# A change to a kernel

A Trainium2 kernel in Tile. Each change is traced through the code before it is run; then its result is given, and at the end why.

## The inputs

From the reference program:

~~~python
D_MODEL = 1024
BATCH = 1
SEQ = 512
DEPTH = 1
POOL_WINDOWS = (2, 4, 8, 16)
POOL_GROUPS = len(POOL_WINDOWS)
POOL_WIDTH = D_MODEL
POOL_GROUP = POOL_WIDTH // POOL_GROUPS
SGU_CHUNK = 128
SGU_WIDTH = D_MODEL
SGU_HEADS = 8
SGU_HEAD_DIM = SGU_WIDTH // SGU_HEADS
N_BRANCHES = 2
IN_WIDTH = POOL_WIDTH + 2 * SGU_WIDTH + N_BRANCHES * D_MODEL
D_FF = 2816
CONV_WIDTH = 3
PLE_DIM = 256
EPS = 1e-6
kernel_name = "hybrid_pool_sgu_convffn_ple"
_drawn_inputs = setup_inputs
def setup_inputs(seed: int = 0) -> dict:
    key = jax.random.key(seed)
    ks = jax.random.split(key, 24)
    f32 = jnp.float32
    L, D = DEPTH, D_MODEL
    def nrm(k, shape, scale):
        return jax.random.normal(k, shape, f32) * scale
    def gain(k, shape):
        return 1.0 + 0.05 * jax.random.normal(k, shape, f32)
    return {
        "x": nrm(ks[0], (BATCH, SEQ, D), 1.0),
        "p": nrm(ks[1], (DEPTH, BATCH, SEQ, PLE_DIM), 1.0),
        "mix_norm": gain(ks[2], (L, D)),
        "w_in": nrm(ks[3], (L, D, IN_WIDTH), D ** -0.5),
        "w_pool": nrm(ks[4], (L, POOL_GROUPS, POOL_GROUP, POOL_GROUP), POOL_GROUP ** -0.5),
        "pool_scale": gain(ks[5], (L, POOL_WIDTH)),
        "sgu_norm": gain(ks[6], (L, SGU_WIDTH)),
        "w_spatial": nrm(ks[7], (L, SGU_HEADS, SGU_CHUNK, SGU_CHUNK), 0.5 * SGU_CHUNK ** -0.5),
        "b_spatial": gain(ks[8], (L, SGU_HEADS, SGU_CHUNK)),
        "w_branch_a": nrm(ks[9], (L, POOL_WIDTH, D), POOL_WIDTH ** -0.5),
        "w_branch_b": nrm(ks[10], (L, SGU_WIDTH, D), SGU_WIDTH ** -0.5),
        "w_out": nrm(ks[11], (L, D, D), D ** -0.5),
        "ffn_norm": gain(ks[12], (L, D)),
        "w_up": nrm(ks[13], (L, D, 2 * D_FF), D ** -0.5),
        "conv_w": nrm(ks[14], (L, CONV_WIDTH, 2 * D_FF), CONV_WIDTH ** -0.5),
        "conv_b": nrm(ks[15], (L, 2 * D_FF), 0.02),
        "w_down": nrm(ks[16], (L, D_FF, D), D_FF ** -0.5),
        "ple_norm": gain(ks[17], (L, D)),
        "w_ple_gate": nrm(ks[18], (L, D, D), D ** -0.5),
        "w_ple": nrm(ks[19], (L, PLE_DIM, D), PLE_DIM ** -0.5),
        "final_norm": gain(ks[20], (D,)),
    }
def setup_inputs(seed=0):
    import zlib
    import numpy as np
    out = dict(_drawn_inputs(seed))
    spreads = {}
    factors = {'sgu_norm': 22.593,
     'b_spatial': 3.796,
     'conv_b': 4.319,
     'ple_norm': 74.622,
     'pool_scale': 4.297,
     'ffn_norm': 3.277}
    for name, (base, spread) in spreads.items():
        noise = np.random.default_rng([zlib.crc32(name.encode()), seed]).standard_normal(out[name].shape)
        drawn = base * np.exp(spread * noise) if base else spread * noise
        out[name] = __import__('jax').numpy.asarray(drawn.astype(out[name].dtype))
    for name, factor in factors.items():
        out[name] = (out[name] * factor).astype(out[name].dtype)
    return out
~~~

## The kernel

This version passes the check below. Lines that stand in the diff are not repeated here, as marked.

~~~python
from contextlib import ExitStack
import concourse.bass as bass
import concourse.tile as tile
from concourse import mybir
from concourse.masks import make_identity
F32 = mybir.dt.float32
F32R = mybir.dt.float32r
AF = mybir.ActivationFunctionType
ALU = mybir.AluOpType
PSUM = bass.MemoryType.PSUM
P = 128
T = 512
H = T // 2
D = 1024
KD = D // P
NT = T // P
FF = 2816
KF = FF // P
HEADS = 8
WINDOWS = (2, 4, 8, 16)
PAD = 16
EPS = 1e-6
# ... lines 23 to 123 stand in the diff
        if scale is None:
            S.copy(b[:, 0, :], src)
            V.tensor_tensor(b[:, 1, :], src, b[:, 0, :].bitcast(F32), op=ALU.subtract)
        else:
# ... lines 128 to 133 stand in the diff
        return pr[:, c + i:c + i + 1]
    ones = const.tile([P, P], F32, name="ones")
    V.memset(ones, 1.0)
    ones_r = const.tile([P, P], F32R, name="ones_r")
    S.copy(ones_r, ones)
    wake = pst.tile([P, P], F32, tag="st", name="wake")
    for _ in range(WAKE):
        PE.matmul(wake, ones, ones, start=True, stop=True)
    ident = const.tile([P, P], F32, name="ident")
    make_identity(nc, ident)
    neghalf = const.tile([P, NT], F32, name="neghalf")
    V.memset(neghalf, -0.5)
    edge = const.tile([P, len(WINDOWS), PAD], F32, name="edge")
    for gi, w in enumerate(WINDOWS):
        for t in range(w - 1):
            G.memset(edge[:, gi, t:t + 1], float(w) / float(t + 1))
    def rstd_of(ss):
        ms = small.tile([P, NT], F32, tag="ms", name="ms")
        V.tensor_scalar(ms, ss, 1.0 / D, EPS, op0=ALU.mult, op1=ALU.add)
        r = small.tile([P, NT], F32, tag="rt", name="rt")
        G.tensor_tensor(r, ms, neghalf, op=ALU.pow)
        return r
    class Norm:
        def __init__(self):
            self.acc = None
        def add(self, x):
            if self.acc is None:
                self.acc = tmp.tile([P, T], F32, tag="acc", name="acc", bufs=2)
                S.activation(self.acc, x, AF.Square)
            else:
                sq = work("sq")
                S.activation(sq, x, AF.Square)
                V.tensor_tensor(self.acc, self.acc, sq, op=ALU.add)
        def token(self):
            ss = pst.tile([P, NT], F32, tag="st", name="ss")
            for b in range(NT):
                PE.matmul(ss[:, b:b + 1], self.acc[:, b * P:(b + 1) * P], ones[:, 0:1], start=True, stop=True)
# ... lines 171 to 327 stand in the diff
        S.activation(cc, z, AF.Identity, scale=col(C_CW, 3 * i + 2), bias=col(C_CB, i))
        V.scalar_tensor_tensor(cc[:, 1:], z[:, :T - 1], col(C_CW, 3 * i + 1), cc[:, 1:],
                               op0=ALU.mult, op1=ALU.add)
        V.scalar_tensor_tensor(cc[:, 2:], z[:, :T - 2], col(C_CW, 3 * i), cc[:, 2:],
                               op0=ALU.mult, op1=ALU.add)
        return cc
    h = []
    for i in range(KF):
        a = conv(2 * i)
        S.activation(a, a, AF.Gelu)
        b = conv(2 * i + 1)
        V.tensor_tensor(a, a, b, op=ALU.mult)
        h.append(split(a))
# ... lines 341 to 420 stand in the diff
    a = {k: np.asarray(v) for k, v in i.items()}
# ... lines 422 to 427 stand in the diff
    up = ft(a["w_up"][0])
    cw, cb = a["conv_w"][0], a["conv_b"][0]
    def pairs(z):
        return np.stack([z[:KF], z[KF:]], 1).reshape(z.shape)
    cwt = pairs(cw.T.reshape(2 * KF, P, 3)).transpose(1, 0, 2).reshape(P, -1)
    cbt = pairs(cb.reshape(2 * KF, P)).T
    par = np.concatenate([cols(a["mix_norm"][0]), cols(a["pool_scale"][0]), cols(a["sgu_norm"][0]),
                          cols(a["ffn_norm"][0]), cols(a["ple_norm"][0]), cwt, cbt], 1)
    o = {
        "xT": a["x"][0].T.reshape(KD, P, T),
        "pT": a["p"][0, 0].T.reshape(2, P, T),
# ... lines 439 to 457 stand in the diff
    return {k: np.ascontiguousarray(o[k]) for k in _ORDER}
def kernel(**inputs):
    import concourse.bacc as bacc
    from concourse.bass_utils import run_bass_kernel_spmd
    arrays = _layout(inputs)
    nc = bacc.Bacc("TRN2", target_bir_lowering=False, num_devices=1)
    args = [nc.dram_tensor(f"in_{n}", arrays[n].shape, F32, kind="ExternalInput").ap() for n in _ORDER]
    out = nc.dram_tensor("out", (NT, P, D), F32, kind="ExternalOutput").ap()
    with tile.TileContext(nc) as tc, ExitStack() as ctx:
        trunk(ctx, tc, *args, out)
    r = run_bass_kernel_spmd(nc, [{f"in_{n}": arrays[n] for n in _ORDER}], core_ids=[0])
    return r.results[0]["out"].reshape(1, T, D)
~~~

## The check

Each version is built for the chip and then run in the instruction-level simulator with its race detector on. The run must end, and the outputs must be finite and agree with the reference within bounds. A version can fail by a data race, a semaphore race, a deadlock, NaN or inf, wrong values, a read of memory that it has not written, or a refusal by the build. The simulator fills memory that was never written with NaN and refuses most reads of bytes that still belong to an earlier tile. Tile gives a tile its slot at its first write; tiles of one tag take their slots in the order in which the code first writes them, while other ready work may be reordered; a deadlock over slots is found when the kernel is built. The race detector takes semaphore waits and drains, with what follows from them, as order. Queue order serves between TensorE's matmuls and transposes, except in the row-tile case below; on another engine it does not order a compute instruction's write after an earlier compute instruction's read, whatever the distance. It also counts as data races, when nothing orders them, two engines on one PSUM bank and 32-partition quadrant, reads included; two matmuls from different row tiles of one tiling mode into one bank and quadrant; and two Pool instructions in which different Q7 cores both read or both write the same 16 partitions, the cores being counted from each operand's start partition. A wait on an engine's compute instruction covers its earlier compute instructions. Most reads of SBUF or PSUM bytes last written under another tensor's name are refused, padding included.

## Change 1, to the kernel above

~~~diff
--- before.py
+++ after.py
@@ -23,101 +23,126 @@
 CW = 1024
 AHEAD = 2
 WAKE = 9
+NBLK = 34
+WB = 4
+HK = KD // 2
+LOADS = 4
 C_MIX, C_POOL, C_SGU, C_FFN, C_PLE = (8 * i for i in range(5))
 C_CW = 40
 C_CB = C_CW + 3 * 2 * KF
 NPAR = C_CB + 2 * KF
-def trunk(ctx, tc, xT, pT, wsT, par, bsp, w_p0, w_p1, w_v, w_u, w_ga, w_gb, w_pl,
+def trunk(ctx, tc, xT, pT, wsT, par, bsp, w_u0, w_u1, w_v, w_ga, w_gb, w_p, w_pl,
           w_a, w_b, w_o, w_up, w_dn, w_g, w_ple, gfin, out):
     nc = tc.nc
     const = ctx.enter_context(tc.tile_pool(name="const", bufs=1))
-    wp = ctx.enter_context(tc.tile_pool(name="wp", bufs=3))
-    xp = ctx.enter_context(tc.tile_pool(name="xp", bufs=8))
-    xgp = ctx.enter_context(tc.tile_pool(name="xgp", bufs=8))
-    blk = ctx.enter_context(tc.tile_pool(name="blk", bufs=22))
+    wp = ctx.enter_context(tc.tile_pool(name="wp", bufs=WB))
+    blk = ctx.enter_context(tc.tile_pool(name="blk", bufs=NBLK))
     tmp = ctx.enter_context(tc.tile_pool(name="tmp", bufs=1))
     small = ctx.enter_context(tc.tile_pool(name="small", bufs=2))
-    ps = ctx.enter_context(tc.tile_pool(name="ps", bufs=7, space=PSUM))
     pst = ctx.enter_context(tc.tile_pool(name="pst", bufs=1, space=PSUM))
+    ps = ctx.enter_context(tc.tile_pool(name="ps", bufs=5, space=PSUM))
+    psb = ctx.enter_context(tc.tile_pool(name="psb", bufs=1, space=PSUM))
     V, S, G, PE = nc.vector, nc.scalar, nc.gpsimd, nc.tensor
-    def chunk(src, cols=CW, keep=False, first=False):
-        raw = wp.tile([P, CW], F32, tag="raw", name="raw", bufs=3)
-        pool, th, tl = (blk, "blk", "blk") if keep else (wp, "hi", "lo")
-        hi = pool.tile([P, CW], F32R, tag=th, name="whi")
-        lo = pool.tile([P, CW], F32R, tag=tl, name="wlo")
-        nc.sync.dma_start(raw[:, :cols], src)
+    def block(name, shape=(2, T), dtype=F32):
+        return blk.tile([P, *shape], dtype, tag="blk", name=name)
+    def parts(raw, cols=CW, first=False):
+        hi = wp.tile([P, CW], F32R, tag="hi", name="whi")
+        lo = wp.tile([P, CW], F32R, tag="lo", name="wlo")
         (V.tensor_copy if first else S.copy)(hi[:, :cols], raw[:, :cols])
         V.tensor_tensor(lo[:, :cols], raw[:, :cols], hi[:, :cols].bitcast(F32), op=ALU.subtract)
         return hi, lo
     todo = []
+    loaded = []
     ready = []
+    def load_raw(src):
+        raw = block("raw", (CW,))
+        n = src.shape[-1]
+        nc.sync.dma_start(raw[:, :n], src)
+        return raw
     def plan(src, cols=CW, **kw):
-        todo.append((src, cols, kw))
-    def take(ahead=AHEAD):
-        while todo and len(ready) <= ahead:
-            src, cols, kw = todo.pop(0)
-            ready.append(chunk(src, cols, **kw))
+        got = []
+        todo.append((lambda: got.append(load_raw(src)), lambda: parts(got[0], cols, **kw)))
+    def plan_seven(w):
+        raw = {}
+        def unit(need, dst, kk, add=None):
+            def load():
+                if need:
+                    raw[need, kk] = load_raw(w["abdc".index(need), kk])
+            def cut():
+                t = raw[dst, kk]
+                if add:
+                    V.tensor_tensor(t, t, raw[add, kk], op=ALU.add)
+                return parts(t)
+            todo.append((load, cut))
+        for need, dst, add in (("a", "a", None), ("b", "a", "b"), ("c", "a", "c"), (None, "b", "c"),
+                               ("d", "a", "d"), (None, "d", None), (None, "c", None)):
+            for kk in range(2):
+                unit(need, dst, kk, add)
+    def prepare(loads=LOADS):
+        while todo and len(loaded) < loads:
+            load, cut = todo.pop(0)
+            load()
+            loaded.append(cut)
+        ready.append(loaded.pop(0)())
+    def take(ahead=AHEAD, loads=LOADS):
+        while (todo or loaded) and len(ready) <= ahead:
+            prepare(loads)
         return ready.pop(0)
+    flat = "p k f -> p (k f)"
     for k in range(KD):
-        plan(w_p0[k], 4 * P, first=k > 0)
-    flat = "p k f -> p (k f)"
+        plan(w_u0[k], 4 * P, first=k > 0)
     for f in range(KD - 4):
-        plan(w_p1[f].rearrange(flat))
-    for fh in range(2):
-        for kp in range(KD // 2):
-            plan(w_v[fh, kp].rearrange(flat))
-    for g2 in range(2):
+        plan(w_u1[f].rearrange(flat))
+    plan_seven(w_v)
+    plan_seven(w_ga)
+    plan_seven(w_gb)
+    def plan_map(g2):
         plan(w_pl[g2].rearrange("p g k d -> p (g k d)"))
-    for f in range(KD):
-        plan(w_ga[f].rearrange(flat))
-        plan(w_a[f].rearrange(flat))
-    for f in range(KD):
-        plan(w_u[f].rearrange(flat))
-    for f in range(KD):
-        plan(w_gb[f].rearrange(flat))
-        plan(w_b[f].rearrange(flat))
+    for i in range(KD):
+        plan(w_p[i].rearrange(flat))
+        plan(w_b[i // 4, i % 4].rearrange(flat))
+        if i in (4, 7):
+            plan_map(i // 5)
+    for i in range(KD):
+        plan(w_a[i // 4, i % 4].rearrange(flat))
     for f in range(KD):
         plan(w_o[f].rearrange(flat))
     for i in range(2 * KF):
         plan(w_up[i].rearrange(flat))
     DK = [(k0, min(8, KF - k0)) for k0 in range(0, KF, 8)]
-    for f in range(KD):
+    ORDER = [f for k in range(HK) for f in (k, HK + k)]
+    def plan_down(f, k0, n):
+        plan(w_dn[f, :, k0:k0 + n, :].rearrange(flat), n * P)
+    for f in ORDER[:-2]:
         for k0, n in DK:
-            plan(w_dn[f, :, k0:k0 + n, :].rearrange(flat), n * P)
+            plan_down(f, k0, n)
+    for k0, n in DK:
+        for f in ORDER[-2:]:
+            plan_down(f, k0, n)
     for k in range(2):
         plan(w_ple[k])
-    for k in range(KD):
-        plan(w_g[k], keep=True)
-    def mm3(o, w, a, first, last):
+    plan_seven(w_g)
+    def mm3(o, w, a, first, last, **kw):
         (wh, wl), (ah, al) = w, a
-        PE.matmul(o, wh, ah, start=first, stop=False)
-        PE.matmul(o, wh, al, start=False, stop=False)
-        PE.matmul(o, wl, ah, start=False, stop=last)
+        PE.matmul(o, wh, ah, start=first, stop=False, **kw)
+        PE.matmul(o, wh, al, start=False, stop=False, **kw)
+        PE.matmul(o, wl, ah, start=False, stop=last, **kw)
     def wslice(c, j, n=P):
         return c[0][:, j * n:(j + 1) * n], c[1][:, j * n:(j + 1) * n]
     def act(b, sl=slice(None)):
         return b[:, 0, sl], b[:, 1, sl]
     def work(name):
-        return tmp.tile([P, T], F32, tag="work", name=name, bufs=8)
-    def padded(name):
-        t = tmp.tile([P, PAD + T], F32, tag="pad", name=name, bufs=4)
-        G.memset(t[:, :PAD], 0.0)
-        return t
+        return tmp.tile([P, T], F32, tag="work", name=name, bufs=14)
     def bank():
         return ps.tile([P, T], F32, tag="mm", name="mm")
-    def project(chunks, acts):
-        o = bank()
-        n = len(acts)
-        k = 0
-        for c, m in chunks:
-            for j in range(m):
-                mm3(o, wslice(c, j), act(acts[k]), k == 0, k == n - 1)
-                k += 1
+    def proj8(acts, o=None):
+        o = bank() if o is None else o
+        c = take()
+        for k in range(KD):
+            mm3(o, wslice(c, k), act(acts[k]), k == 0, k == KD - 1)
         return o
-    def proj8(acts):
-        return project([(take(), KD)], acts)
     def split(src, scale=None):
-        b = blk.tile([P, 2, T], F32R, tag="blk", name="blk")
+        b = block("blk", (2, T), F32R)
         split_into(b, src, scale)
         return b
     def split_into(b, src, scale=None):
@@ -128,6 +153,8 @@
             S.activation(b[:, 0, :], src, AF.Copy, scale=scale)
             V.scalar_tensor_tensor(b[:, 1, :], src, scale, b[:, 0, :].bitcast(F32),
                                    op0=ALU.mult, op1=ALU.subtract)
+    def later(t, src):
+        V.tensor_copy(t, src)
     pr = const.tile([P, NPAR], F32, name="pr")
     nc.scalar.dma_start(pr[:, :KD], par[:, :KD])
     def col(c, i):
@@ -171,157 +198,275 @@
             return rstd_of(ss)
         def row(self, r):
             rb = pst.tile([P, T], F32, tag="st", name="rb")
-            dh = tmp.tile([P, PAD + T], F32R, tag="pad", name="dh", bufs=4)
-            dl = tmp.tile([P, PAD + T], F32R, tag="pad", name="dl", bufs=4)
+            dh, dl = (tmp.tile([P, T], F32R, tag="work", name=n, bufs=14) for n in ("dh", "dl"))
             for b in range(NT):
                 c = slice(b * P, (b + 1) * P)
                 V.tensor_scalar_mul(dh[:, c], ident, r[:, b:b + 1])
                 V.scalar_tensor_tensor(dl[:, c], ident, r[:, b:b + 1], dh[:, c].bitcast(F32),
                                        op0=ALU.mult, op1=ALU.subtract)
-            PE.matmul(rb, ones_r, dh[:, :T], start=True, stop=False)
-            PE.matmul(rb, ones_r, dl[:, :T], start=False, stop=True)
-            return rb
-        def row_sb(self, r):
-            rb = self.row(r)
+            PE.matmul(rb, ones_r, dh, start=True, stop=False)
+            PE.matmul(rb, ones_r, dl, start=False, stop=True)
             R = tmp.tile([P, T], F32, tag="R", name="R")
             S.copy(R, rb)
             return R
+    seeded = [psb.tile([P, T], F32, tag=f"sd{n}", name="sd") for n in range(2)]
+    def combine(k, s1, s2, E):
+        d = work("d").rearrange("p (a t) -> p a t", a=2)
+        e = work("e").rearrange("p (a t) -> p a t", a=2)
+        E.tensor_tensor(d[:, 0], s1[:, H:], s2[:, H:], op=ALU.subtract)
+        E.tensor_tensor(d[:, 1], d[:, 0], s1[:, :H], op=ALU.subtract)
+        E.tensor_tensor(e[:, 0], s1[:, :H], s1[:, H:], op=ALU.subtract)
+        E.tensor_tensor(e[:, 1], s2[:, :H], d[:, 1], op=ALU.add)
+        o = []
+        for src in (d, e):
+            t = block("cmb", (2, 2, H), F32R)
+            S.copy(t[:, :, 0], src)
+            V.tensor_tensor(t[:, :, 1], src, t[:, :, 0].bitcast(F32), op=ALU.subtract)
+            o.append(t)
+        return o
+    class Operand:
+        def __init__(self, whole, cmb):
+            self.whole, self.cmb = whole, cmb
+        def get(self, c, k, j):
+            if c in ("A11", "A12", "A22"):
+                t, c0 = self.whole[k + (HK if c[2] == "2" else 0)], H if c[1] == "2" else 0
+            else:
+                i = ("D", "S2", "S3", "E").index(c)
+                t, c0 = self.cmb[k][i // 2][:, i % 2], 0
+            return act(t, slice(c0 + j * P, c0 + (j + 1) * P))
+    def seven(op, drain, fill=(), tail=False):
+        fill = list(fill)
+        def product(o, c, first=False):
+            for kk in range(2):
+                w = take()
+                for j in range(2):
+                    for k2 in range(2):
+                        k = 2 * kk + k2
+                        mm3(o[j], op.get(c, k, j), wslice(w, k2, T), first and k == 0, k == HK - 1, skip_group_check=True)
+                if fill:
+                    fill.pop(0)()
+        a, c = [bank() for _ in range(2)], [None] * 2
+        product(a, "A11", first=True)
+        for j in range(2):
+            S.copy(seeded[j], a[j])
+        c = [bank() for _ in range(2)]
+        product(c, "D", first=True)
+        product(seeded, "S2")
+        u = [[work("u") for _ in range(2)] for _ in range(2)]
+        for j in range(2):
+            S.copy(u[0][j], seeded[j])
+        product(seeded, "S3")
+        for j in range(2):
+            S.copy(u[1][j], seeded[j])
+        for j in range(2):
+            V.tensor_tensor(u[1][j], c[j], u[1][j], op=ALU.subtract)
+            drain(1, j, 1, u[1][j], 0)
+        product(seeded, "A22")
+        for j in range(2):
+            drain(1, j, 0, seeded[j], 0)
+        product(a, "A12")
+        for j in range(2):
+            drain(0, j, 0, a[j], 0)
+        if not tail:
+            product(c, "E")
+            for j in range(2):
+                V.tensor_tensor(u[0][j], c[j], u[0][j], op=ALU.subtract)
+                drain(0, j, 1, u[0][j], 0)
+        else:
+            ws = [take() for _ in range(2)]
+            for j, c0, n in ((0, 0, T), (1, 0, H), (1, H, H)):
+                sl = slice(c0, c0 + n)
+                for k in range(HK):
+                    w = [z[:, sl] for z in wslice(ws[k // 2], k % 2, T)]
+                    mm3(c[j][:, sl], op.get("E", k, j), w, False, k == HK - 1, skip_group_check=True)
+                V.tensor_tensor(u[0][j][:, sl], c[j][:, sl], u[0][j][:, sl], op=ALU.subtract)
+                drain(0, j, 1, u[0][j][:, sl], c0)
+        for f in fill:
+            f()
+    def by_token(acts, fh, banks, kps, between=None):
+        for kp in kps:
+            c = take()
+            for b in range(NT):
+                for kk in range(2):
+                    k = 2 * kp + kk
+                    mm3(banks[b], act(acts[k], slice(b * P, (b + 1) * P)), wslice(c, kk, T), k == 0, k == KD - 1)
+    x2 = []
     x = []
     xg = []
     nm = Norm()
-    pool_o = [bank() for _ in range(4)]
+    uo = [bank() for _ in range(4)]
     def load(k):
-        xt = xp.tile([P, T], F32, tag="x", name="x")
-        nc.sync.dma_start(xt, xT[k])
-        x.append(xt)
-    src, cols, kw = todo.pop(0)
-    ready.append(chunk(src, cols, **kw))
+        if k % 2 == 0:
+            x2.append(block("x"))
+        x.append(x2[-1][:, k % 2])
+        nc.sync.dma_start(x[k], xT[k])
+    prepare(1)
     load(0)
     for k in range(KD):
         if k + 1 < KD:
             load(k + 1)
-        xt = x[k]
-        b = xgp.tile([P, 2, T], F32R, tag="xg", name="xg")
-        split_into(b, xt, col(C_MIX, k))
-        c = take(1)
+        b = split(x[k], col(C_MIX, k))
+        c = take(1, 1)
         for f in range(4):
-            mm3(pool_o[f], wslice(c, f), act(b), k == 0, k == KD - 1)
+            mm3(uo[f], wslice(c, f), act(b), k == 0, k == KD - 1)
         if k:
             nm.add(x[k - 1])
         xg.append(b)
     nm.add(x[KD - 1])
     nc.scalar.dma_start(pr[:, KD:], par[:, KD:])
     r_tok = nm.token()
-    pool_o.append(proj8(xg))
-    R = nm.row_sb(r_tok)
-    pool_o.append(proj8(xg))
-    wsm = blk.tile([P, HEADS, P], F32, tag="blk", name="wsm")
-    V.tensor_copy(wsm[:, 0, :1], x[KD - 1][:, :1])
-    nc.scalar.dma_start(wsm, wsT)
-    G.affine_select(wsm, wsm, pattern=[[0, HEADS], [1, P]], compare_op=ALU.is_ge, fill=0.0,
-                    base=0, channel_multiplier=-1)
-    bB = blk.tile([P, HEADS, P], F32, tag="blk", name="bB")
-    V.tensor_copy(bB[:, 0, :1], x[KD - 1][:, :1])
-    nc.scalar.dma_start(bB, bsp.rearrange("(o h) t -> o h t", o=1).to_broadcast([P, HEADS, P]))
-    pooled = []
+    uo.append(proj8(xg))
+    R = nm.row(r_tok)
+    uo.append(proj8(xg, seeded[0]))
+    uo.append(proj8(xg, seeded[1]))
+    uu = [block("u") for _ in range(KD // 2)]
+    cmb = []
+    def half(z, f):
+        return z[f // 2][:, f % 2]
     for f in range(KD):
-        o = pool_o[f] if f < len(pool_o) else proj8(xg)
-        z = padded("z")
-        V.tensor_tensor(z[:, PAD:], o, R, op=ALU.mult)
-        gi = f // 2
-        w = WINDOWS[gi]
-        cur, d = z, 1
-        while d < w:
-            nxt = padded("win")
-            V.tensor_tensor(nxt[:, PAD:], cur[:, PAD:], cur[:, PAD - d:PAD + T - d], op=ALU.add)
-            cur, d = nxt, 2 * d
-        V.tensor_tensor(cur[:, PAD:PAD + w - 1], cur[:, PAD:PAD + w - 1], edge[:, gi, :w - 1], op=ALU.mult)
-        pd = work("pd")
-        V.scalar_tensor_tensor(pd, cur[:, PAD:], 1.0 / w, z[:, PAD:], op0=ALU.mult, op1=ALU.subtract)
-        pooled.append(split(pd))
-    vt = [blk.tile([P, D], F32, tag="blk", name="vt") for _ in range(NT)]
+        o = uo[f] if f < len(uo) else proj8(xg)
+        u = half(uu, f)
+        V.tensor_tensor(u, o, R, op=ALU.mult)
+        S.activation(u, u, AF.Gelu)
+        if f % 2:
+            k = f // 2
+            s = []
+            for i in (k, HK + k):
+                s.append(work("sx"))
+                S.activation(s[-1], x[i], AF.Copy, scale=col(C_MIX, i))
+            cmb.append(combine(k, *s, V))
+    X = Operand(xg, cmb)
+    vt = [block("vt") for _ in range(NT)]
     vss = small.tile([P, 2, NT], F32, tag="vss", name="vss")
-    for fh in range(2):
-        os_ = [bank() for _ in range(NT)]
-        for kp in range(KD // 2):
-            c = take()
-            for b in range(NT):
-                for kk in range(2):
-                    k = 2 * kp + kk
-                    mm3(os_[b], act(xg[k], slice(b * P, (b + 1) * P)), wslice(c, kk, T), k == 0, k == KD - 1)
-        for b in range(NT):
-            vv = vt[b][:, fh * T:(fh + 1) * T]
-            S.activation(vv, os_[b], AF.Gelu, scale=r_tok[:, b:b + 1])
-            sq = work("sqv")
-            S.activation(sq, vv, AF.Square, accum_out=vss[:, fh, b:b + 1])
+    def drain_v(th, j, fh, src, c0):
+        b = 2 * th + j
+        S.activation(vt[b][:, fh], src, AF.Gelu, scale=r_tok[:, b:b + 1])
+        sq = work("sqv")
+        S.activation(sq, vt[b][:, fh], AF.Square, accum_out=vss[:, fh, b:b + 1])
+    seven(X, drain_v)
     vs = small.tile([P, NT], F32, tag="vs", name="vs")
     V.tensor_tensor(vs, vss[:, 0, :], vss[:, 1, :], op=ALU.add)
     rv = rstd_of(vs)
     for b in range(NT):
         V.tensor_scalar_mul(vt[b], vt[b], rv[:, b:b + 1])
+    wsm = block("wsm", (HEADS, P))
+    bB = block("bB", (HEADS, P))
+    for t, src in ((wsm, wsT), (bB, bsp.rearrange("(o h) t -> o h t", o=1).to_broadcast([P, HEADS, P]))):
+        later(t[:, 0, :1], uu[-1][:, 1, :1])
+        nc.scalar.dma_start(t, src)
+    G.affine_select(wsm, wsm, pattern=[[0, HEADS], [1, P]], compare_op=ALU.is_ge, fill=0.0,
+                    base=0, channel_multiplier=-1)
+    def head(f):
+        mx = bank()
+        for n in range(NT):
+            PE.matmul(mx[:, n * P:(n + 1) * P], vt[n].rearrange("p a t -> p (a t)")[:, f * P:(f + 1) * P], wsm[:, f, :],
+                      start=True, stop=True)
+        t_ = work("mx")
+        bb = bB[:, f:f + 1, :].to_broadcast([P, NT, P])
+        by_chunk = "p (n t) -> p n t"
+        V.scalar_tensor_tensor(t_.rearrange(by_chunk, n=NT), mx.rearrange(by_chunk, n=NT), col(C_SGU, f), bb,
+                               op0=ALU.mult, op1=ALU.add)
+        u = half(uu, f)
+        V.tensor_tensor(u, u, t_, op=ALU.mult)
+    def gate(op, fill=()):
+        g = [None] * NT
+        def drain(th, j, fh, src, c0):
+            b = 2 * th + j
+            if g[b] is None:
+                g[b] = block("sg")
+            S.activation(g[b][:, fh], src, AF.Sigmoid, scale=r_tok[:, b:b + 1])
+        seven(op, drain, fill)
+        return g
+    def nothing():
+        pass
+    ga = gate(X, [nothing] * 3 + [(lambda f=f: head(f)) for f in range(HEADS)])
+    gb = gate(X)
+    def pool(f):
+        o = proj8(xg)
+        z = work("z")
+        V.tensor_tensor(z, o, R, op=ALU.mult)
+        gi = f // 2
+        w = WINDOWS[gi]
+        cur, d = z, 1
+        while d < w:
+            nxt = work("win")
+            G.tensor_copy(nxt[:, :d], cur[:, :d])
+            V.tensor_tensor(nxt[:, d:], cur[:, d:], cur[:, :T - d], op=ALU.add)
+            cur, d = nxt, 2 * d
+        V.tensor_tensor(cur[:, :w - 1], cur[:, :w - 1], edge[:, gi, :w - 1], op=ALU.mult)
+        pd = work("pd")
+        V.scalar_tensor_tensor(pd, cur, 1.0 / w, z, op0=ALU.mult, op1=ALU.subtract)
+        return split(pd)
+    su = [split(half(uu, f)) for f in range(KD)]
+    pooled = []
     yp = []
-    for g2 in range(2):
+    def group_maps(g2):
         c = take()
         for gg in range(2):
             g = 2 * g2 + gg
             for dt in range(2):
                 o = bank()
                 for k in range(2):
-                    j = (gg * 2 + k) * 2 + dt
-                    mm3(o, wslice(c, j), act(pooled[2 * g + k]), k == 0, k == 1)
+                    mm3(o, wslice(c, (gg * 2 + k) * 2 + dt), act(pooled[2 * g + k]), k == 0, k == 1)
                 yp.append(split(o, col(C_POOL, 2 * g + dt)))
-    def gate(Rb, acts):
-        o = proj8(acts)
-        gt = work("gt")
-        V.tensor_tensor(gt, o, Rb, op=ALU.mult)
-        S.activation(gt, gt, AF.Sigmoid)
-        return gt
-    A = [blk.tile([P, 2, T], F32, tag="blk", name="A") for _ in range(KD // 2)]
-    for f in range(KD):
-        gt = gate(R, xg)
-        o = proj8(yp)
-        V.tensor_tensor(A[f // 2][:, f % 2, :], o, gt, op=ALU.mult)
-    su = []
-    for f in range(KD):
-        o = proj8(xg)
-        u = work("u")
-        V.tensor_tensor(u, o, R, op=ALU.mult)
-        S.activation(u, u, AF.Gelu)
-        mx = bank()
-        for n in range(NT):
-            PE.matmul(mx[:, n * P:(n + 1) * P], vt[n][:, f * P:(f + 1) * P], wsm[:, f, :], start=True, stop=True)
-        t_ = work("mx")
-        bb = bB[:, f:f + 1, :].to_broadcast([P, NT, P])
-        by_chunk = "p (n t) -> p n t"
-        V.scalar_tensor_tensor(t_.rearrange(by_chunk, n=NT), mx.rearrange(by_chunk, n=NT), col(C_SGU, f), bb,
-                               op0=ALU.mult, op1=ALU.add)
-        V.tensor_tensor(u, u, t_, op=ALU.mult)
-        su.append(split(u))
+    for i in range(KD):
+        pooled.append(pool(i))
+        fh = i // 4
+        if i % 4 == 0:
+            banks = [bank(), bank(), *seeded]
+        by_token(su, fh, banks, [i % 4])
+        if i % 4 == 3:
+            for b in range(NT):
+                V.tensor_tensor(gb[b][:, fh], banks[b], gb[b][:, fh], op=ALU.mult)
+        if i in (4, 7):
+            group_maps(i // 5)
+    for fh in range(2):
+        banks = [bank() for _ in range(NT)] if fh == 0 else [bank(), *seeded, bank()]
+        by_token(yp, fh, banks, range(KD // 2))
+        for b in range(NT):
+            V.tensor_tensor(ga[b][:, fh], banks[b], ga[b][:, fh], op=ALU.mult)
+            V.tensor_tensor(ga[b][:, fh], ga[b][:, fh], gb[b][:, fh], op=ALU.add)
+    x2.clear()
+    x.clear()
+    for k in range(KD):
+        if k % 2 == 0:
+            x2.append(block("x"))
+        x.append(x2[-1][:, k % 2])
+        later(x[k][:, :1], ga[0][:, 0, :1])
+        nc.scalar.dma_start(x[k], xT[k])
     m = []
-    for f in range(KD):
-        gt = gate(R, xg)
-        o = proj8(su)
-        V.tensor_tensor(gt, o, gt, op=ALU.mult)
-        V.tensor_tensor(gt, gt, A[f // 2][:, f % 2, :], op=ALU.add)
-        m.append(split(gt))
+    def turn(fs):
+        for f in fs:
+            tp = bank()
+            for b in range(NT):
+                PE.transpose(tp[:, b * P:(b + 1) * P], ga[b][:, f // 4, f % 4 * P:(f % 4 + 1) * P], ident)
+            m.append(split(tp))
     def residual(f, o, cg, nm=None):
-        xn = x[f]
-        V.tensor_tensor(xn, o, xn, op=ALU.add)
-        b = xgp.tile([P, 2, T], F32R, tag="xg", name="xg")
-        split_into(b, xn, col(cg, f))
+        V.tensor_tensor(x[f], o, x[f], op=ALU.add)
+        b = split(x[f], col(cg, f))
         if nm is not None:
-            nm.add(xn)
+            nm.add(x[f])
         return b
     nm = Norm()
-    xg = [residual(f, proj8(m), C_FFN, nm) for f in range(KD)]
-    def up():
-        return proj8(xg)
-    up_o = [up()]
+    xg = []
+    turn(range(HK))
+    c = [take(), take()]
+    for f in range(2):
+        for k in range(HK):
+            mm3(seeded[f], wslice(c[f], k), act(m[k]), k == 0, False)
+    turn(range(HK, KD))
+    for f in range(2):
+        for k in range(HK, KD):
+            mm3(seeded[f], wslice(c[f], k), act(m[k]), False, k == KD - 1)
+        xg.append(residual(f, seeded[f], C_FFN, nm))
+    for f in range(2, KD):
+        xg.append(residual(f, proj8(m), C_FFN, nm))
+    up_o = [proj8(xg)]
     r_tok = nm.token()
-    up_o.append(up())
-    R = nm.row_sb(r_tok)
+    up_o.append(proj8(xg))
+    R = nm.row(r_tok)
     def conv(i):
-        o = up_o[i] if i < len(up_o) else up()
+        o = up_o[i] if i < len(up_o) else proj8(xg)
         z = work("up")
         V.tensor_tensor(z, o, R, op=ALU.mult)
         cc = work("cc")
@@ -341,80 +486,91 @@
     pp = []
     for k in range(2):
         pt = work("pt")
+        later(pt[:, :1], h[0][:, 0, :1].bitcast(F32))
         nc.scalar.dma_start(pt, pT[k])
-        ph, pl = (tmp.tile([P, PAD + T], F32R, tag="pad", name=n, bufs=4)[:, :T] for n in ("ph", "pl"))
-        S.copy(ph, pt)
-        V.tensor_tensor(pl, pt, ph.bitcast(F32), op=ALU.subtract)
-        pp.append((ph, pl))
-    xg2 = []
-    for f in range(KD):
-        ch = [(take(), n) for _, n in DK]
-        xg2.append(residual(f, project(ch, h), C_PLE))
-    ple = [blk.tile([P, D], F32, tag="blk", name="ple") for _ in range(NT)]
+        pp.append(act(split(pt)))
+    gB = block("gB", (D,))
+    later(gB[:, :1], h[0][:, 0, :1].bitcast(F32))
+    nc.scalar.dma_start(gB, gfin.rearrange("(o f) -> o f", o=1).to_broadcast([P, D]))
+    whole = [None] * KD
+    cmb = []
+    def down(fs):
+        os_ = [bank() for _ in fs]
+        for k0, n in DK:
+            for o in os_:
+                c = take()
+                for k in range(n):
+                    mm3(o, wslice(c, k), act(h[k0 + k]), k0 + k == 0, k0 + k == KF - 1)
+        for f, o in zip(fs, os_):
+            V.tensor_tensor(x[f], o, x[f], op=ALU.add)
+    def operands(k):
+        s = []
+        for i in (k, HK + k):
+            s.append(work("sx"))
+            S.activation(s[-1], x[i], AF.Copy, scale=col(C_PLE, i))
+            whole[i] = split(s[-1])
+        cmb.append(combine(k, *s, V))
+    for f in ORDER[:-2]:
+        down([f])
+        if f >= HK:
+            operands(f - HK)
+    down(ORDER[-2:])
+    operands(HK - 1)
+    ple = [block("ple") for _ in range(NT)]
     c = [take() for _ in range(2)]
-    wg = []
     for b in range(NT):
-        wg += [take(), take()]
         for fh in range(2):
             o = bank()
             for k in range(2):
-                pk = [z[:, b * P:(b + 1) * P] for z in pp[k]]
-                mm3(o, pk, wslice(c[k], fh, T), k == 0, k == 1)
-            S.copy(ple[b][:, fh * T:(fh + 1) * T], o)
-    gB = blk.tile([P, D], F32, tag="blk", name="gB")
-    nc.scalar.dma_start(gB, gfin.rearrange("(o f) -> o f", o=1).to_broadcast([P, D]))
+                mm3(o, [z[:, b * P:(b + 1) * P] for z in pp[k]], wslice(c[k], fh, T), k == 0, k == 1)
+            S.copy(ple[b][:, fh], o)
     def rstd_1(sums):
         ms = small.tile([P, 1], F32, tag="fms", name="fms")
         V.tensor_scalar(ms, sums[0], 1.0 / D, EPS, op0=ALU.mult, op1=ALU.add)
         for s in sums[1:]:
             V.scalar_tensor_tensor(ms, s, 1.0 / D, ms, op0=ALU.mult, op1=ALU.add)
-        r = small.tile([P, 1], F32, tag="fr", name="fr", bufs=4)
+        r = small.tile([P, 1], F32, tag="fr", name="fr", bufs=8)
         G.tensor_tensor(r, ms, neghalf[:, :1], op=ALU.pow)
         return r
+    xt = []
+    r_emb = []
     for b in range(NT):
         tok = slice(b * P, (b + 1) * P)
-        last = b == NT - 1
-        if last:
-            groups = [[(bank(), 0)], [(bank()[:, :H], T)], [(bank()[:, :H], T + H)]]
-        else:
-            groups = [[(bank(), 0), (bank(), T)]]
-        xt = []
+        xt.append(block("xt"))
         xss = small.tile([P, 2], F32, tag="xss", name="xss")
         for fh in range(2):
             tp = bank()
             for j in range(4):
                 PE.transpose(tp[:, j * P:(j + 1) * P], x[4 * fh + j][:, tok], ident)
-            t_ = work("xt")
-            S.copy(t_, tp)
-            S.activation(tp, t_, AF.Square, accum_out=xss[:, fh:fh + 1])
-            xt.append(t_)
-        r_emb = rstd_1([xss[:, 0:1], xss[:, 1:2]])
-        fss = small.tile([P, 3], F32, tag="fss", name="fss")
-        n = 0
-        for group in groups:
-            for k in range(KD):
-                for ob, c0 in group:
-                    w = [z[:, c0:c0 + ob.shape[-1]] for z in wg[k]]
-                    mm3(ob, act(xg2[k], tok), w, k == 0, k == KD - 1)
-            for ob, c0 in group:
-                m = ob.shape[-1]
-                pc = ple[b][:, c0:c0 + m]
-                xc = xt[c0 // T][:, c0 % T:c0 % T + m]
-                S.activation(ob, ob, AF.Sigmoid, scale=r_emb)
-                V.tensor_tensor(pc, ob, pc, op=ALU.mult)
-                V.tensor_tensor(xc, xc, pc, op=ALU.add)
-                S.activation(ob, xc, AF.Square, accum_out=fss[:, n:n + 1])
-                V.tensor_tensor(pc, xc, gB[:, c0:c0 + m], op=ALU.mult)
-                n += 1
-        r = rstd_1([fss[:, i:i + 1] for i in range(n)])
-        for c0 in range(0, D, T):
-            ot = ple[b][:, c0:c0 + T]
-            if c0 and last:
-                S.activation(ot, ot, AF.Copy, scale=r)
-            else:
-                V.tensor_scalar_mul(ot, ot, r)
-            nc.sync.dma_start(out[b, :, c0:c0 + T], ot)
-_ORDER = ["xT", "pT", "wsT", "par", "bsp", "w_p0", "w_p1", "w_v", "w_u", "w_ga", "w_gb", "w_pl",
+            S.copy(xt[b][:, fh], tp)
+            S.activation(tp, xt[b][:, fh], AF.Square, accum_out=xss[:, fh:fh + 1])
+        r_emb.append(rstd_1([xss[:, 0:1], xss[:, 1:2]]))
+    fss = [small.tile([P, 3], F32, tag="fss", name="fss", bufs=NT) for _ in range(NT)]
+    seen = [0] * NT
+    done = [0] * NT
+    def drain_g(th, j, fh, src, c0):
+        b = 2 * th + j
+        n = src.shape[-1]
+        pc = ple[b][:, fh, c0:c0 + n]
+        xc = xt[b][:, fh, c0:c0 + n]
+        S.activation(src, src, AF.Sigmoid, scale=r_emb[b])
+        V.tensor_tensor(pc, src, pc, op=ALU.mult)
+        V.tensor_tensor(xc, xc, pc, op=ALU.add)
+        S.activation(src, xc, AF.Square, accum_out=fss[b][:, seen[b]:seen[b] + 1])
+        V.tensor_tensor(pc, xc, gB[:, fh * T + c0:fh * T + c0 + n], op=ALU.mult)
+        seen[b] += 1
+        done[b] += n
+        if done[b] == D:
+            r = rstd_1([fss[b][:, i:i + 1] for i in range(seen[b])])
+            for g in range(2):
+                ot = ple[b][:, g]
+                if g and b == 1:
+                    S.activation(ot, ot, AF.Copy, scale=r)
+                else:
+                    V.tensor_scalar_mul(ot, ot, r)
+                nc.sync.dma_start(out[b, :, g * T:(g + 1) * T], ot)
+    seven(Operand(whole, cmb), drain_g, tail=True)
+_ORDER = ["xT", "pT", "wsT", "par", "bsp", "w_u0", "w_u1", "w_v", "w_ga", "w_gb", "w_p", "w_pl",
           "w_a", "w_b", "w_o", "w_up", "w_dn", "w_g", "w_ple", "gfin"]
 def _layout(i):
     import numpy as np
@@ -422,6 +578,11 @@
     def ft(w):
         K, F = w.shape
         return w.reshape(K // P, P, F // P, P).transpose(2, 1, 0, 3)
+    def th(w):
+        return w.reshape(KD // 2, 2, P, 2, T).transpose(3, 0, 2, 1, 4)
+    def sv(w):
+        z = w.reshape(2, 2, 2, P, 2, T).transpose(0, 4, 1, 3, 2, 5)
+        return z.reshape(4, 2, P, 2 * T)
     def cols(v):
         return v.reshape(-1, P).T
     w_in = a["w_in"][0]
@@ -439,19 +600,19 @@
         "wsT": a["w_spatial"][0].transpose(2, 0, 1),
         "par": par,
         "bsp": a["b_spatial"][0],
-        "w_p0": w_in[:, :T].reshape(KD, P, T),
-        "w_p1": ft(w_in[:, T:D]),
-        "w_u": ft(w_in[:, D:2 * D]),
-        "w_v": w_in[:, 2 * D:3 * D].reshape(KD // 2, 2, P, 2, T).transpose(3, 0, 2, 1, 4),
-        "w_ga": ft(w_in[:, 3 * D:4 * D]),
-        "w_gb": ft(w_in[:, 4 * D:]),
+        "w_u0": w_in[:, D:D + T].reshape(KD, P, T),
+        "w_u1": ft(w_in[:, D + T:2 * D]),
+        "w_v": sv(w_in[:, 2 * D:3 * D]),
+        "w_ga": sv(w_in[:, 3 * D:4 * D]),
+        "w_gb": sv(w_in[:, 4 * D:]),
+        "w_p": ft(w_in[:, :D]),
         "w_pl": a["w_pool"][0].reshape(2, 2, 2, P, 256).transpose(0, 3, 1, 2, 4),
-        "w_a": ft(a["w_branch_a"][0]),
-        "w_b": ft(a["w_branch_b"][0]),
+        "w_a": th(a["w_branch_a"][0]),
+        "w_b": th(a["w_branch_b"][0]),
         "w_o": ft(a["w_out"][0]),
         "w_up": pairs(up),
         "w_dn": ft(a["w_down"][0]),
-        "w_g": a["w_ple_gate"][0].reshape(KD, P, D),
+        "w_g": sv(a["w_ple_gate"][0]),
         "w_ple": a["w_ple"][0].reshape(2, P, D),
         "gfin": a["final_norm"],
     }
~~~

### Trace

1. The diff, hunk by hunk.
 - Constants: `NBLK = 34`, `WB = 4`, `HK = 4`, `LOADS = 4`. Pools `xp` and `xgp` go, `wp` has 4 slots for each of `hi` and `lo`, and `blk` grows from 22 to 34 slots of 4096 bytes. PSUM is `ps` 5, `pst` 1, `psb` 2.
 - Weights: raw weight blocks move into tag `blk`, and `plan_seven` forms sums in place. The plan is reordered.
 - `x`, `xg`, `uu`, `vt`, `wsm`, `bB`, gates, `cmb`, `whole`, `raw`, `gB`, `ple` and `xt` all use tag `blk`. `pad` goes and `work` has 14 slots.
 - `seven` does products with seeded PSUM banks. Pool windows, branch maps, `turn`, `residual` and the first two `w_o` outputs are rewritten.
 - The tail: `down` in order 0,4,1,5,2,6,3,7, with `operands(k)` between, then `seven(..., tail=True)`.
 - The layout gains `sv` and `th`.

2. Space. `wp` is 8·4096 = 32768 and `blk` is 34·4096 = 139264. `tmp` is 14·2048 + 2·2048 + 2048 = 34816. Constants are about 2688 and `small` about 768. The sum is 210304 bytes, against about 208 KiB = 212992 usable according to the Trainium skill's SBUF page. It fits. PSUM has 5+1+2 = 8 banks, exactly full.

3. Algebra of `seven`. `sv` makes index 0..3 = B11, B12, B21, B22, and `"abdc"` names them a, b, d, c. `combine` gives D = A21−A22, S2 = D−A11, S3 = A11−A21, E = A12+S2. The planned weights are B11, B11+B12, that plus B22, B12+B22, then B11+B12+B22+B21, B21, B22.
 - C22 = D(B11+B12) − A11B11 − S2(B11+B12+B22) − S3(B12+B22): B11 gives 0, B12 gives D−S2−S3 = A21, B22 gives −S2−S3 = A22.
 - C21: B11 gives A11+S2+A22 = A21, B12 and B22 give 0, B21 gives A22.
 - C12: B11 gives 0, B12 gives D−S2 = A11, B22 gives E−S2 = A12.
 - C11 is direct. The values are right.

4. Does the seed survive? `S.copy(seeded[j], a[j])` is a ScalarE write, and `product(seeded, "S2")` has start False. The Trainium skill's PSUM page says that such writes do not change the bits, and that matmuls accumulate only where the bit is set. Before the first `seven`, `uo.append(proj8(xg, seeded[0]))` and its twin wrote all 512 columns of both banks. Each is a tile allocated once in `psb`, so no other tile clears its bits. Each later seed also follows full-bank matmuls. The suspicion closes.

5. Banks. `seven` holds `a` and `c` = 4 of 5, and `head` takes the fifth in turn. In the pool loop two `ps` banks stay open beside `seeded`, leaving three to rotate. No shortage shows.

6. Weight order. `pool(i)` takes `w_p[i]`, `by_token` takes `w_b[i//4,i%4]`, and `group_maps` follows at 4 and 7, as planned. The last two outputs of `down` take `k0`-major, as `plan_down` does. The final `seven` takes 6·2 + 2 = 14 units, equal to the plan. `hi`/`lo`: two held plus two ready is 4 = `WB`.

7. Slots of `blk` in the first half. A `seven` holds at most 8 raws (a, b, c, d twice), reached when unit 9 is loaded, before its first drain. In the `ga` gate: `xg` 8, `uu` 4, `cmb` 8, `vt` 4, `wsm`, `bB` make 26, plus 8 is 34. That is exactly the limit; b0 is released at the next cut, before the first `sg`. In the pool loop at i=4 the peak is `xg` 8, `ga` 4, `gb` 4, `su` 8, `pooled` 5, raws 4 = 33; afterwards `su` falls by two per trip. This closes.

8. Slots during `conv`. `h.append(split(a))` adds one block per trip. With `h` 21, `xg` 8 and `x` 4 there are 33, so only one raw fits although program order wants up to four. Is that stuck? Raws wait for earlier cuts, which are not held back by a later load. All 44 `w_up` raws precede `h[20]` in first-write order (take 41 already loads unit 46), so the last matmuls can run and release `xg`. The pressure can be relieved by reordering ready work, so no cycle is established here.

9. Slots during `down`. After the `conv` loop the live blocks with later uses are:
 - `h`: 22, since every output in `down` runs `act(h[k0 + k])` over all of KF = 22;
 - `x`: 4 pair blocks, read again by `PE.transpose(tp..., x[4 * fh + j][:, tok], ident)`;
 - `pp`: 2, from `pp.append(act(split(pt)))`, read by the `ple` matmuls;
 - `gB`: 1, first written by `later(gB[:, :1], ...)` before `down`, read in `drain_g`.

 The total is 29, leaving 5 for raws and everything else.

10. Each call of `operands(k)` writes `whole[i] = split(s[-1])` twice and two `cmb` blocks: `t = block("cmb", (2, 2, H), F32R)`. That is 4 blocks, all kept for the final `seven`. `ORDER[:-2]` is 0,4,1,5,2,6, so `if f >= HK: operands(f - HK)` fires three times before `down(ORDER[-2:])`.
 - After `operands(0)`: 29 + 4 = 33.
 - In `operands(1)`: `whole[1]` makes 34 even with no raw resident; `whole[5]` needs slot 35.
 - Program demand before the last `down` is 29 + 12 = 41, raws not counted.

11. Could reordering free a block, as in step 8? No `h` block is released before outputs 3 and 7 have read it. With `w_up` as units 0..43, `w_dn` is units 44..67, three per output, and outputs 3 and 7 share units 62..67. `operands(1)` follows the take of unit 55; at take n the loads reach unit n+5, so unit 60 is the last raw first written before it. Units 62..67 are raws of the same tag, first written after `operands(1)` in the code. They cannot overtake `whole[5]`, and `whole[5]` waits for a slot.
 - `h` waits for units 62..67, and these wait behind `whole[5]`.
 - `x`, `pp` and `gB` are read only after `down`; `whole[0]`, `whole[4]` and the first `cmb` pair wait for the final `seven`.
 - Raws of units up to 60 can at best all be cut, which leaves 34 occupied slots and none free.

 Neither the 4 `wp` slots nor any PSUM choice affects this count. The cycle closes on every schedule.

12. Remaining places. The re-read of `x` from DRAM is preceded by `later(x[k][:, :1], ga[0]...)`. The pool-window heads are copied by `G.tensor_copy`, SBUF only. VectorE instructions in the new code have at most one PSUM input. No fault is found there.

13. Weighing. The arithmetic, seeding, banks and space hold. The deciding fault is the `blk` tag: 29 long-lived blocks plus 4 per `operands` call exceed 34 in the second call, and the blocks that could be released depend on later raws of the same tag. This is certain and does not depend on timing. The forecast is a slot deadlock, found when the kernel is built.

Verdict before the run: it deadlocks (chance of passing: 5 in 100).

### Result

The version deadlocked.

~~~text
DeadlockException: Deadlock detected!
Tile blk_5056 (needed by I-5057, InstTensorCopy from kernel.py::150) is waiting for a slot of tag 'blk' (without tag= or offset=, a tile's tag is its name) of pool 'blk' (bufs=34); all of that tag's slots are held by blk_3006, blk_3085, blk_3164, blk_3243, blk_3322, blk_3401, blk_3480, blk_3559, blk_3638, blk_3717, blk_3796, blk_3875, blk_3954, blk_4033, blk_4112, blk_4191, blk_4270, blk_4349, blk_4428, blk_4507, blk_4586, blk_4665, blk_4671, blk_4677, blk_4857, blk_4862, blk_5051, cmb_4871, cmb_4874, gB_4680, x_2521, x_2526, x_2531, x_2536.
If the tiles on a line above must be live at the same time, raise bufs= for their tag or give some of them another tag.
  line 627, in kernel: with tile.TileContext(nc) as tc, ExitStack() as ctx:
~~~

## Trying a fix

Steps 9 to 11 found this: `blk_5056` is `whole[5]`, refused in `operands(1)`. The 34 holders are 22 `h`, `pp` (`blk_4671`, `blk_4677`), `whole[0]`, `whole[4]`, `whole[1]` (`blk_4857`, `blk_4862`, `blk_5051`), two `cmb`, `gB`, four `x`; no raw remains.

~~~diff
--- before.py
+++ after.py
@@ -513,8 +513,7 @@
     for f in ORDER[:-2]:
         down([f])
-        if f >= HK:
-            operands(f - HK)
     down(ORDER[-2:])
-    operands(HK - 1)
+    for k in range(HK):
+        operands(k)
     ple = [block("ple") for _ in range(NT)]
     c = [take() for _ in range(2)]
~~~

With `operands` after the last `down`, `h` leaves first. During `down`, 29 blocks and at most 4 raws make 33. Afterwards `x` 4, `pp` 2, `gB`, `whole` 8, `cmb` 8, `ple` 4 and 5 raws make 32; `pp` leaves, and four `xt` reach exactly 34. Then `x` leaves, and `seven` peaks at 25 plus 8 raws, 33. The narrow fit closes; the remaining risk is a value or race fault that the deadlock hid. Chance of passing: 83 in 100.

The patched version passed the check.

The run confirms that the patch cures the fault for the check: the build finds slots, and the patched version's outputs, reads and races pass in the simulator, though it was not run on a chip. In the code, three `operands` calls no longer stand between outputs of `down`. The counts of 33 and 34 fit but were not measured. No other printed place needs mending.

## Why change 1 failed

The rule that decides the case stands under The check: tiles of one tag are first written in code order, so a tile without a slot also holds back every later tile of its tag. Before the change, `x` and the operands of the last product had pools of their own, `xp` and `xgp`, and `pp` used tag `pad`. The weights of `down` used the tags `raw`, `hi` and `lo` of pool `wp`, so none of these blocks could keep such a weight from its slot.

On a chip. The build stops while the instructions are being ordered, so no program exists and nothing reaches a chip.

The trace in hindsight. The forecast was right. Step 10 decided it with "`whole[5]` needs slot 35", and step 11 shows why no raw can free one.

Step 11 is false in one clause: "`x`, `pp` and `gB` are read only after `down`". `x` is also read inside `down`, by `V.tensor_tensor(x[f], o, x[f], op=ALU.add)`, and by `operands`. Its blocks still stay live until the final transposes, so the count stands.

The failing build got past the places of steps 7 and 8 before it stopped, so their slot doubts are settled. The patched version left the lines of steps 3 to 5 as they were and passed, which bears out the values, the seeds and the banks. No step rested on left-out lines.

To carry over. When several long-lived groups are moved into one pool tag, add up the blocks live at each new first write. Where they exceed the slots, check whether some holder's last reader can run without a tile of that tag first written later in the code. If none can, no slot comes free and the build deadlocks.
